# A change to a kernel

A Trainium2 kernel in raw Bass. Each change is traced through the code before it is run; then its result is given, and at the end why.

## The inputs

From the reference program:

~~~python
D_MODEL = 1024
BATCH = 1
SEQ = 256
DEPTH = 2
HEAD_DIM = 64
S5_WIDTH = D_MODEL // 4
S5_GROUP = 16
S5_GROUPS = S5_WIDTH // S5_GROUP
S5_STATE = 64
MOBA_WIDTH = 3 * D_MODEL // 8
MOBA_HEADS = MOBA_WIDTH // HEAD_DIM
GDN_WIDTH = 3 * D_MODEL // 8
GDN_HEADS = GDN_WIDTH // HEAD_DIM
MIX_WIDTH = S5_WIDTH + MOBA_WIDTH + GDN_WIDTH
IN_SIZES = (S5_WIDTH, MOBA_WIDTH, MOBA_WIDTH, MOBA_WIDTH,
            GDN_WIDTH, GDN_WIDTH, GDN_WIDTH, GDN_WIDTH, GDN_HEADS, GDN_HEADS)
IN_COLS = sum(IN_SIZES)
MOBA_BLOCK = 256
MOBA_TOPK = 3
MOBA_QBLOCK = 32
GDN_CHUNK = 64
CONV_WIDTH = 4
D_FF = 7 * D_MODEL // 2
N_EXPERTS = 8
TOP_K = 2
N_DENSE = (DEPTH + 1) // 2
N_MOE = DEPTH // 2
DEEPNORM_ALPHA = (2 * DEPTH) ** 0.25
DEEPNORM_BETA = (8 * DEPTH) ** -0.25
LN_EPS = 1e-5
RMS_EPS = 1e-6
kernel_name = "hymba_s5_moba_gdn_deepnorm_moe"
F32 = jnp.float32
~~~

The reference program's inputs, by name, type and shape:

~~~text
x: float32 [1, 256, 1024]
w_in: float32 [2, 1024, 2956]
w_out: float32 [2, 1024, 1024]
s5_lam_re: float32 [2, 16, 64]
s5_lam_im: float32 [2, 16, 64]
s5_log_dt: float32 [2, 16]
s5_b_re: float32 [2, 16, 64, 16]
s5_b_im: float32 [2, 16, 64, 16]
s5_c_re: float32 [2, 16, 16, 64]
s5_c_im: float32 [2, 16, 16, 64]
s5_d: float32 [2, 16, 16]
s5_glu_w: float32 [2, 256, 256]
s5_glu_b: float32 [2, 256]
gdn_conv_w: float32 [2, 4, 1152]
gdn_a_log: float32 [2, 6]
gdn_dt_bias: float32 [2, 6]
gdn_norm_w: float32 [2, 64]
ln1_g: float32 [2, 1024]
ln1_b: float32 [2, 1024]
ln2_g: float32 [2, 1024]
ln2_b: float32 [2, 1024]
ffn_w_gate: float32 [1, 1024, 3584]
ffn_w_up: float32 [1, 1024, 3584]
ffn_w_down: float32 [1, 3584, 1024]
moe_router: float32 [1, 1024, 8]
moe_w_gate: float32 [1, 8, 1024, 3584]
moe_w_up: float32 [1, 8, 1024, 3584]
moe_w_down: float32 [1, 8, 3584, 1024]
~~~

## The kernel

This version passes the check below. Parts that the changes do not touch are left out, as marked.

~~~python
from contextlib import ExitStack
import numpy as np
import concourse.bass as bass
from concourse import mybir
ALU = mybir.AluOpType
ACT = mybir.ActivationFunctionType
F32 = mybir.dt.float32
F32R = mybir.dt.float32r
I32 = mybir.dt.int32
U32 = mybir.dt.uint32
AX_X = mybir.AxisListType.X
P = 128
D = 1024
T = 256
L = 2
NB = T // P
KT = D // P
S5W, MBW, GDW = 256, 384, 384
HD = 64
NH = 6
CH = 64
NC = T // CH
ST = 8
FF = 3584
FC = FF // 512
NE = 8
ROWS = 17 * P
ALPHA = float((2 * L) ** 0.25)
SCALE = HD ** -0.5
NEG = -1.0e30
C_U, C_Q, C_K, C_V = 0, 256, 640, 1024
C_G, C_Z = 1408, 2560
IN_COLS = 2956
ZAB = IN_COLS - C_Z
WIN = [(0, 512), (512, 512), (1024, 384), (1408, 512), (1920, 512), (2432, 524)]
SLOT = KT * 524
SLOTS = 4
PIECE = 2048
RAWS, PARTS = 7, 3
TOKENS_AT = 16
SEQ = [(w, 0, p) for w in "GU" for p in range(2)]
# ... lines 42 to 44 left out
AT = {key: r for r, key in enumerate(SEQ)}
NP = len(SEQ)
OPENING = SEQ[0:4]
ROUND = SEQ[4:NP - 2] + [(w, FC, p) for w in "GU" for p in range(2)] + SEQ[NP - 2:]
LAST = SEQ[4:]
R0 = len(OPENING)
# ... lines 51 to 53 left out
CO = {n: 128 * i for i, n in enumerate(_names)} | {n: 128 * len(_names) + 64 * i for i, n in enumerate(_halves)}
C_REV = 128 * len(_names) + 64 * len(_halves)
C_EPS6, C_EPS5, C_HPI, C_ONE = C_REV + 8, C_REV + 9, C_REV + 10, C_REV + 11
CW = C_REV + 12
# ... lines 58 to 62 left out
    def put(name, v):
        n = CH if name in _halves else P
        c[:, CO[name]:CO[name] + n] = v
# ... lines 66 to 85 left out
PO, PW = {}, 0
# ... lines 87 to 90 left out
A_XT, A_SLOTS = 0, KT * T
A_ZS = A_SLOTS + SLOTS * SLOT
A_ZF = A_ZS + 12544
A_PHASE = A_ZF + 9248
ARENA = A_PHASE + 2 * ST * T
A_RAW = A_SLOTS
A_XS = A_RAW + RAWS * PIECE
A_HI = A_XS + 2 * D * NB
A_LO = A_HI + PARTS * PIECE
A_HT = A_LO + PARTS * PIECE
A_SG = A_HT + 4096
A_H = A_SG + 1024
A_PK = A_H + 1024
assert A_PK + 1024 <= A_PHASE
O_BP, O_CP, O_M, O_S = 0, 2304, 4352, 8448
O_PT = 8448
O_LA, O_U, O_DT, O_T, O_A, O_MM = 0, 1536, 2304, 3072, 4608, 6144
O_SQ, O_RN, O_TG = 512, 2816, 512
O_Y, O_SIG = 11264, 12032
O_QKV, O_Z = 0, 2304
O_UT, O_QKM, O_MV, O_CIN, O_GW = 3072, 3584, 5120, 5888, 8736
O_KV, O_KG, O_KD, O_UP, O_WT, O_VP, O_O, O_ST = 3072, 4608, 5376, 6144, 6912, 7680, 8448, 3072
def build(nc, x_in, w_in, w_out, consts, params, s5_b, glu_w, ln, wg, wu, wd, mg, mu, md, zeros, xg_rows, y_rows, out):
    ctx = ExitStack()
    with ctx:
        def sb(name, cols, dt=F32):
            return ctx.enter_context(nc.sbuf_tensor(name, [P, cols], dt))
        sems = {}
        def sem(name):
            sems[name] = ctx.enter_context(nc.semaphore(name))
            return sems[name]
        arena = sb("arena", ARENA)
        arena_at = nc.sbuf_base - 4 * ARENA
        def parts(name, at, cols):
            return nc.alloc_sbuf_tensor_at(name, [P, cols], F32R, offset=arena_at + 4 * at)
        x = sb("x", NB * D)[:, :].rearrange("p (b d) -> p b d", b=NB)
# ... lines 127 to 129 left out
        score_rows = sb("score_rows", NH * 3 * P)
        lnrow = score_rows[:, 0:2 * D].rearrange("p (g d) -> p g d", g=2)
        phase = arena[:, A_PHASE:A_PHASE + 2 * ST * T]
        s5s = sb("s5s", 24 * L * ST)
        small = sb("small", 256)
        count_i = sb("count_i", 2, I32)
        row_of = sb("row_of", 4, U32)
        rt = sb("rt", 160)
        ps = ctx.enter_context(nc.psum_tensor("ps", [P, 8, 512], F32))
        def C(name, rows=slice(0, P)):
            return cst[rows, CO[name]:CO[name] + (CH if name in _halves else P)]
        ident = C("ident")
        def slot(s):
            return arena[:, A_SLOTS + s * SLOT:A_SLOTS + (s + 1) * SLOT]
        def zs(o, n):
            return arena[:, A_ZS + o:A_ZS + o + n]
        def zf(o, n):
            return arena[:, A_ZF + o:A_ZF + o + n]
# ... lines 148 to 166 left out
        def by_pair(o):
            return zs(o, 12 * CH).rearrange("p (i c) -> p i c", i=12)
        def kk_col(i):
            return P * (i % 4 if i < 6 else i % 2 if i < 8 else i - 8)
        def chunk_rows(c):
            return slice(CH * c, CH * (c + 1))
        tg, dt_, U, Tm, A = by_pair(O_TG), by_pair(O_DT), by_pair(O_U), by_pair(O_T), by_pair(O_A)
        M = [by_pair(O_MM), by_pair(O_MM + 1536)]
        LA = zs(O_LA, 24 * CH).rearrange("p (i w c) -> p i w c", i=12, w=2)
# ... lines 176 to 183 left out
        S = zf(O_ST, 384).rearrange("p (j e) -> p j e", j=3)
# ... lines 185 to 189 left out
        xs_x = [t[:, :].rearrange("p (k t) -> p k t", k=KT) for t in xs]
        hT_d = [[parts(f"hTd{i}{q}", A_HT + 2048 * i + 1024 * q, 1024) for q in range(2)] for i in range(2)]
        hT_e = [[parts(f"hTe{i}{q}", (A_HT, A_HT + 1024, A_PK)[i] + 512 * q, 512) for q in range(2)] for i in range(3)]
        ye = arena[:, A_HT + 2048:A_HT + 2048 + D]
        xg_in = arena[:, A_HT + 3072:A_HT + 3072 + D]
        pick = score_rows[:, 2 * D:2 * D + T].rearrange("p (b s) -> p b s", b=2)
        y_in = arena[:, A_RAW:A_RAW + 4 * D].rearrange("p (b k d) -> p b k d", b=2, k=2)
        xg = [parts(f"xg{q}", A_XT + D * q, D) for q in range(2)]
        sg = arena[:, A_SG:A_SG + 1024]
        hh = arena[:, A_H:A_H + 1024]
        def sm(a, n):
            return small[:, a:a + n]
        ab = sm(0, 24).rearrange("p (b c) -> p b c", b=2)
# ... lines 203 to 209 left out
        def by_bh(t):
            return t.rearrange("p (r j b) -> p b j r", r=2, j=3)
        slot_loaded = [sem(f"slot_loaded_{s}") for s in range(SLOTS)]
        raw_loaded = [sem(f"raw_loaded_{s}") for s in range(RAWS)]
        hi_ready, lo_ready, piece_used = sem("hi_ready"), sem("lo_ready"), sem("piece_used")
# ... lines 215 to 254 left out
        gate_silu, h_ready, ht_psum, ht_hi, ht_lo, down_part = (
            sem(n) for n in ("gate_silu", "h_ready", "ht_psum", "ht_hi", "ht_lo", "down_part"))
        lg_psum, gate_exp_in, gate_exp, sel_ready, pos_psum, route_ready = (
            sem(n) for n in ("lg_psum", "gate_exp_in", "gate_exp", "sel_ready", "pos_psum", "route_ready"))
        xg_zeroed, rows_ready, x_scattered, x_scaled, xg_loaded = (
            sem(n) for n in ("xg_zeroed", "rows_ready", "x_scattered", "x_scaled", "xg_loaded"))
        xg_psum, xg_hi, xg_lo = (sem(n) for n in ("xg_psum", "xg_hi", "xg_lo"))
        ye_ready, y_stored, y_all = sem("ye_ready"), sem("y_stored"), sem("y_all")
        pick_ready = sem("pick_ready")
        y_gathered = [sem(f"y_gathered_{b}") for b in range(NB)]
        out_ready, out_stored = sem("out_ready"), sem("out_stored")
        dve_step, act_step, pool_step = sem("dve_step"), sem("act_step"), sem("pool_step")
        def at(i, each, n):
            return n if i is None else i * each + (each + n)
        def by_block(q, l=0):
            return ps[:, q if l else (4, 3, 0, 1)[q], :].rearrange("p (k t) -> p k t", k=4)
        AFTER_H = [AT["G", 1, 0]] + [AT["D", j - 1, 0] for j in range(1, FC)]
        def h_bank(j):
            return 4 if j else 0
        class Order:
            def __init__(self, eng, s):
                self.eng, self.s, self.n = eng, s, 0
            def __call__(self, ins):
                ins.then_inc(self.s, 1)
                self.n += 1
            def wait(self):
                if self.n:
                    self.eng.wait_ge(self.s, self.n)
            def then(self, ins):
                self(ins)
                self.wait()
        def in_chunk(l, c):
            c0, n = WIN[c]
            return w_in[l].rearrange("(k p) n -> p k n", p=P)[:, :, c0:c0 + n], KT * n
        def tall(w, j):
            return w.rearrange("(k p) n -> p k n", p=P)[:, 4 * j:4 * (j + 1), :]
        def piece(wg_, wu_, wd_, r):
            w, j, p = SEQ[r] if isinstance(r, int) else r
            if w == "D":
                return wd_.rearrange("(k p) n -> p k n", p=P)[:, 4 * j + 2 * p:4 * j + 2 * p + 2, :]
            return (wg_ if w == "G" else wu_).rearrange("(k p) f -> p k f", p=P)[:, 4 * p:4 * p + 4,
                                                                                 512 * j:512 * (j + 1)]
        def tiles_of(t, w):
            return t[:, 0:PIECE].rearrange("p (k n) -> p k n", k=2 if w == "D" else 4)
        def turned_in(j):
            return 2 if j % FC == 0 else j % 2
        def slot_wide(s, n=512):
            return slot(s)[:, 0:KT * n].rearrange("p (k n) -> p k n", k=KT)
        def slot_tall(s):
            return slot(s)[:, 0:4096].rearrange("p (k n) -> p k n", k=4)
# ... lines 305 to 324 left out
            def first_pieces(l, *w):
                for r in range(RAWS):
                    if r < 4:
                        sp.wait_ge(proj_psum, 13 * l + (10, 10, 13, 13)[r])
                    elif r < 6:
                        sp.wait_ge(wo_used, l + 1)
                    else:
                        sp.wait_ge(res_psum, 4 * (l + 1))
                    sp.dma_start(tiles_of(raw[r], SEQ[r][0]), piece(*w, r)).then_inc(raw_loaded[r], 16)
            def expert_weights(e):
                return [w[0, bass.ds(e, 1)].rearrange("one a b -> (one a) b") for w in (mg, mu, md)]
            def next_piece(r, *w):
                if r != RAWS + 1:
                    sp.wait_ge(lo_ready, r - RAWS + 1 + (r == RAWS))
                sp.dma_start(tiles_of(raw[r % RAWS], SEQ[r][0]), piece(*w, r)).then_inc(raw_loaded[r % RAWS], 16)
            def expert_piece(i, r, own, following):
                w, j, p = (OPENING + ROUND)[r] if r < NP + R0 else ROUND[r - NP - R0]
                later = r >= NP + R0 or j == FC
                if r != RAWS + 1:
                    sp.wait_ge(lo_ready, at(i, NP, r - RAWS + 1 + (r == RAWS)))
                sp.dma_start(tiles_of(raw[r % RAWS], w), piece(*(following if later else own), (w, j % FC, p)))\
                    .then_inc(raw_loaded[r % RAWS], 16)
            def tokens_of(i, turned=None):
                rows = xg_rows[bass.ds(i * P, P), :] if not isinstance(i, int) else xg_rows[i * P:(i + 1) * P, :]
                if turned is not None:
                    sp.wait_ge(xg_psum, turned)
                sp.dma_start(xg_in, rows).then_inc(xg_loaded, 16)
# ... lines 352 to 431 left out
        def _(pool):
            step = Order(pool, pool_step)
            pool.dma_start(cst[:, C_REV:CW], consts[:, C_REV:CW]).then_inc(tail_loaded, 16)
            pool.dma_start(par[:, :], params).then_inc(par_loaded, 16)
            pool.wait_ge(slot_loaded[0], 16)
            pool.dma_start(cst[:, P:C_REV], consts[:, P:C_REV]).then_inc(cst_loaded, 16)
            pool.dma_start(b_mat, s5_b[0]).then_inc(b_loaded, 16)
            pool.dma_start(gw, glu_w[0]).then_inc(glu_loaded, 16)
            for l in range(L):
                if l:
                    pool.wait_ge(piece_used, NP)
                    pool.dma_start(b_mat, s5_b[1]).then_inc(b_loaded, 16)
                    pool.dma_start(gw, glu_w[1]).then_inc(glu_loaded, 16)
                pool.wait_ge(pt_psum, NH * (l + 1))
                pool.dma_start(lnrow, ln[2 * l].partition_broadcast(P)).then_inc(ln_loaded, 16)
                for g in range(3):
                    pool.wait_ge(la_ready, 3 * l + g + 1)
                    ij = slice(4 * g, 4 * g + 4)
                    ins = pool.tensor_tensor(M[1][:, ij, :], LA[:, ij, 1, :],
                                             C("lv1").unsqueeze(1).to_broadcast([P, 4, CH]), ALU.mult)
                    if g < 2:
                        step(ins)
                ins.then_inc(m_ready, 1)
                for v in range(2, 6):
                    if v == 2:
                        pool.wait_ge(t_psum, 3 * (l + 1))
                        pool.wait_ge(u_ready, 3 * (l + 1))
                    if v > 2:
                        pool.wait_ge(a_psum, 15 * l + 3 * (v - 2))
                    pool.tensor_tensor(M[v % 2], LA[:, :, 1, :],
                                       C(f"lv{v}").unsqueeze(1).to_broadcast([P, 12, CH]), ALU.mult)\
                        .then_inc(m_ready, 1)
                pool.wait_ge(x_ready, 2 * NB * l + NB)
                if l == 0:
                    pool.wait_ge(s5_params, 1)
                    phase_table(pool, step, 1)
                    pool.wait_ge(phase_ready, 2)
                pool.dma_start(lnrow, ln[2 * l + 1].partition_broadcast(P)).then_inc(ln_loaded, 16)
            pool.wait_ge(xg_zeroed, 16)
            pool.wait_ge(rows_ready, 1)
            for k in range(2):
                for b in range(NB):
                    pool.indirect_dma_start(xg_rows, bass.IndirectOffsetOnAxis(ap=row_of[:, 2 * k + b:2 * k + b + 1], axis=0),
                                            x[:, b, :], None).then_inc(x_scattered, 16)
            pool.wait_ge(xt_psum, 16)
            pool.wait_ge(x_scattered, 64)
            pool.tensor_scalar(x, x, ALPHA, None, ALU.mult).then_inc(x_scaled, 1)
            pool.wait_ge(y_all, 1)
            for b in range(NB):
                for k in range(2):
                    pool.indirect_dma_start(y_in[:, b, k, :], None, y_rows,
                                            bass.IndirectOffsetOnAxis(ap=row_of[:, 2 * k + b:2 * k + b + 1], axis=0))\
                        .then_inc(y_gathered[b], 16)
        @block.scalar
        def _(act):
            af = nc.scalar.activation
            step = Order(act, act_step)
            def high_part(i, r):
                act.wait_ge(raw_loaded[r % RAWS], at(i, 16 * NP // RAWS, 16 * (r // RAWS + 1)))
                if i is not None or r >= PARTS:
                    act.wait_ge(piece_used, at(i, NP, r - PARTS + 1))
                af(hi[r % PARTS][:, :], raw[r % RAWS], ACT.Copy).then_inc(hi_ready, 1)
            def tokens_high(n):
                act.wait_ge(xg_psum, n)
                af(xg[0][:, :], ps[:, 2:4, :].rearrange("p a n -> p (a n)"), ACT.Copy).then_inc(xg_hi, 1)
            def channel_mixer():
                for r in range(NP):
# ... lines 499 to 501 left out
                    if (w, p) == ("G", 1):
                        act.wait_ge(piece_used, r + 1)
                        if j:
                            act.wait_ge(h_ready, j)
                        af(sg[:, :], ps[:, 4:6, :].rearrange("p a n -> p (a n)"), ACT.Silu).then_inc(gate_silu, 1)
                    if r in AFTER_H:
                        j = AFTER_H.index(r)
                        act.wait_ge(ht_psum, j + 1)
                        bank = h_bank(j)
                        af(hT_d[j % 2][0][:, :], ps[:, bank:bank + 2, :].rearrange("p a n -> p (a n)"), ACT.Copy)\
                            .then_inc(ht_hi, 1)
            def expert(i, entries, r0, more):
                def turned(j):
                    act.wait_ge(ht_psum, at(i, FC, j + 1))
                    af(hT_e[turned_in(j)][0][:, :], ps[:, 6, :], ACT.Copy).then_inc(ht_hi, 1)
                for r, (w, j, p) in enumerate(entries, r0):
                    if (w, j, p) == ("U", FC - 1, 1):
                        act.wait_ge(piece_used, at(i, NP, r + 1))
                        tokens_high(i + 2)
                    if more or r + PARTS < NP:
                        high_part(i, r + PARTS)
                    if (w, p) == ("G", 1):
                        act.wait_ge(piece_used, at(i, NP, r + 1))
                        act.wait_ge(h_ready, at(i, FC, j))
                        af(sg[:, 0:512], ps[:, 4, :], ACT.Silu).then_inc(gate_silu, 1)
                    if (w, p) == ("D", 0) and (more or j < FC - 1):
                        turned(j + 1)
                if entries is OPENING:
                    turned(0)
                    return
                act.wait_ge(y_stored, i * 16 + 16)
                for c in range(2):
                    if c == 0:
                        act.wait_ge(down_part, i + 4)
                    else:
                        act.wait_ge(piece_used, at(i, NP, r0 + len(entries)))
                    af(ye[:, 512 * c:512 * (c + 1)], ps[:, c, :], ACT.Copy).then_inc(ye_ready, 1)
                act.wait_ge(ye_ready, i * 2 + 2)
                rows = y_rows[i * P:(i + 1) * P, :] if isinstance(i, int) else y_rows[bass.ds(i * P, P), :]
                act.dma_start(rows, ye).then_inc(y_stored, 16)
            def experts(first):
                if first:
                    expert(first, OPENING, 0, True)
                with act.Fori(first, first + NE - 1) as i:
                    expert(i, ROUND, R0, True)
                expert(first + NE - 1, LAST, R0, False)
            for l in range(L):
                n_x = 2 * l
                for q in range(2):
                    act.wait_ge(xt_psum, 4 * n_x + q + 1)
                    af(xT[:, 2 * q:2 * q + 2, :], ps[:, q, :], ACT.Copy).then_inc(xt_act, 1)
                if l == 0:
                    act.wait_ge(par_loaded, 16)
# ... lines 555 to 561 left out
                def evac(n, *pairs):
                    act.wait_ge(proj_psum, 13 * l + n + 1)
                    for k, (dst, src) in enumerate(pairs):
                        ins = af(dst, src, ACT.Copy)
                        if k == len(pairs) - 1:
                            ins.then_inc(proj_evac, 1)
                        else:
                            step(ins)
# ... lines 570 to 656 left out
                def norm(n, blocks=range(NB)):
                    for b in blocks:
                        act.wait_ge(ln_var, NB * n + b + 1)
                        af(std[:, b:b + 1], mvar[:, 1:2], ACT.Sqrt, bias=cst[:, C_EPS5:C_EPS5 + 1])\
                            .then_inc(ln_std, 1)
                def row_copy(q):
                    b, k = q // 2, q % 2 * 4
                    act.wait_ge(xt_psum, 12 + q + 1)
                    af(xT[:, k:k + 4, b * P:(b + 1) * P], by_block(q, 1), ACT.Copy).then_inc(xt_act, 1)
                for q in range(4):
                    b, k = q // 2, q % 2 * 4
# ... lines 668 to 673 left out
                    act.wait_ge(xt_psum, 4 * (n_x + 1) + q + 1)
                    af(xs_x[0][:, k:k + 4, b * P:(b + 1) * P], by_block(q, l), ACT.Copy).then_inc(xs_hi, 1)
                if l == 0:
                    channel_mixer()
                    norm(1)
            act.wait_ge(gate_exp_in, 1)
            af(rt[:, 100:102], rt[:, 98:100], ACT.Exp).then_inc(gate_exp, 1)
            high_part(0, PARTS)
            act.wait_ge(piece_used, NP + 2)
            af(sg[:, :], ps[:, 4:6, :].rearrange("p a n -> p (a n)"), ACT.Silu).then_inc(gate_silu, 1)
            high_part(0, PARTS + 1)
# ... lines 685 to 687 left out
            act.wait_ge(ht_psum, FC + 1)
            af(hT_e[turned_in(0)][0][:, :], ps[:, 6, :], ACT.Copy).then_inc(ht_hi, 1)
            experts(0)
            act.wait_ge(route_ready, 1)
            most = act.value_load(count_i[0:1, 0:1], min_val=0, max_val=T)
            with act.If(most > P):
                for r in range(PARTS):
                    high_part(NE, r)
                experts(NE)
            for b in range(NB):
                act.wait_ge(ln_var, NB * 3 + b + 1)
                af(std[:, b:b + 1], mvar[:, 1:2], ACT.Sqrt, bias=cst[:, C_EPS5:C_EPS5 + 1]).then_inc(ln_std, 1)
        @block.vector
        def _(dve):
            v_ = nc.vector
            tt, ts, stt = v_.tensor_tensor, v_.tensor_scalar, v_.scalar_tensor_tensor
            step = Order(dve, dve_step)
            def pc(name, l, n):
                return par[:, PO[name] + l * n:PO[name] + (l + 1) * n]
            def s5_parameters():
                N = L * ST
# ... lines 709 to 724 left out
                step.then(ts(half, half, -float(np.float32(1.5707963)), None, ALU.max))
                stt(ahalf, half, -1.0, half, ALU.mult, ALU.max).then_inc(s5_reduced, 1)
                step.then(ts(w, a, -100.0, 88.0, ALU.max, ALU.min))
                step.then(ts(w, w, 1.0 / 128, None, ALU.mult))
# ... lines 729 to 810 left out
            def s5_recur(l, t):
                mt = halves[t]
                for jj in range(4):
                    r0 = 16 * 20 + 8 * l + 4 * t + jj
                    rad = s5s[:, r0:r0 + 1].to_broadcast([P, T])
                    for k in range(2):
                        step(v_.tensor_tensor_scan(mt[2 * k + 1][:, jj * T:(jj + 1) * T], rad,
                                                   mt[2 * k][:, jj * T:(jj + 1) * T], 0.0, ALU.mult, ALU.add))
                step.wait()
            def s5_turn(l, t):
                mt = halves[t]
                if t == 0:
                    dve.wait_ge(phase_ready, l + 1)
                cs, sn = (a[:, 4 * t:4 * t + 4, :].rearrange("p j t -> p (j t)") for a in (cos_t, sin_t))
                step(tt(mt[0], mt[1], cs, ALU.mult))
                step.then(stt(mt[2], mt[3], -1.0, sn, ALU.mult, ALU.mult))
                step(tt(mt[1], mt[1], sn, ALU.mult))
                tt(mt[3], mt[3], cs, ALU.mult).then_inc(states_ready, 1)
            def norm(n, banks, sum_of, between=None):
                for b in range(NB):
                    dve.wait_ge(ln_loaded, 16 * (n + 1))
                    for c in range(2):
                        xc = x[:, b, 512 * c:512 * (c + 1)]
                        if banks is not None:
                            sum_of(2 * b + c)
                            step.then(stt(xc, xc, ALPHA, ps[:, banks[2 * b + c], :], ALU.mult, ALU.add))
                        step(v_.bn_stats(stats[:, 6 * c:6 * c + 6], xc))
                    if b and between is not None:
                        between()
                    step.wait()
                    if b:
                        dve.wait_ge(ln_std, NB * n + b)
                    v_.bn_aggr(mvar, stats).then_inc(ln_var, 1)
                    dve.wait_ge(ln_var, NB * n + b + 1)
                    step.then(stt(x[:, b, :], x[:, b, :], mvar[:, 0:1], lnrow[:, 0, :], ALU.subtract, ALU.mult))
                    dve.wait_ge(ln_std, NB * n + b + 1)
                    step.then(v_.reciprocal(rstd, std[:, b:b + 1]))
                    s_done = out_ready if n == 3 else x_ready
                    stt(x[:, b, :], x[:, b, :], rstd, lnrow[:, 1, :], ALU.mult, ALU.add).then_inc(s_done, 1)
                    dve.wait_ge(s_done, (0 if n == 3 else NB * n) + b + 1)
            def x_transposed(n, banks):
                for q in range(2, 4):
                    dve.wait_ge(xt_psum, 4 * n + q + 1)
                    v_.tensor_copy(xT[:, 2 * q:2 * q + 2, :], ps[:, banks[q], :]).then_inc(xt_dve, 1)
            def low_part(i, r):
                dve.wait_ge(hi_ready, at(i, NP, r + 1))
                tt(lo[r % PARTS][:, :], raw[r % RAWS], hi[r % PARTS][:, :].bitcast(F32), ALU.subtract)\
                    .then_inc(lo_ready, 1)
            def tokens_low(n):
                dve.wait_ge(xg_hi, n)
                tt(xg[1][:, :], ps[:, 2:4, :].rearrange("p a n -> p (a n)"), xg[0][:, :].bitcast(F32), ALU.subtract)\
                    .then_inc(xg_lo, 1)
            def channel_mixer():
                for r in range(NP):
                    w, j, p = SEQ[r]
                    if (w, p) == ("U", 1):
                        dve.wait_ge(piece_used, r + 1)
                        dve.wait_ge(gate_silu, j + 1)
                        if j:
# ... lines 870 to 873 left out
                    if r in AFTER_H:
                        j = AFTER_H.index(r)
                        dve.wait_ge(ht_hi, j + 1)
                        bank = h_bank(j)
                        tt(hT_d[j % 2][1][:, :], ps[:, bank:bank + 2, :].rearrange("p a n -> p (a n)"),
                           hT_d[j % 2][0][:, :].bitcast(F32), ALU.subtract).then_inc(ht_lo, 1)
            def expert(i, entries, r0, more):
                def turned(j):
                    dve.wait_ge(ht_hi, at(i, FC, j + 1))
                    tt(hT_e[turned_in(j)][1][:, :], ps[:, 6, :], hT_e[turned_in(j)][0][:, :].bitcast(F32), ALU.subtract)\
                        .then_inc(ht_lo, 1)
                for r, (w, j, p) in enumerate(entries, r0):
                    if (w, p) == ("U", 1):
                        dve.wait_ge(piece_used, at(i, NP, r + 1))
                        dve.wait_ge(gate_silu, at(i, FC, j + 1))
                        dve.wait_ge(ht_psum, at(i, FC, j))
                        tt(hh[:, 0:512], ps[:, 5, :], sg[:, 0:512], ALU.mult).then_inc(h_ready, 1)
                    if (w, j, p) == ("U", FC - 1, 1):
                        tokens_low(i + 2)
                    if more or r + PARTS < NP:
                        low_part(i, r + PARTS)
                    if (w, p) == ("D", 0) and (more or j < FC - 1):
                        turned(j + 1)
                if entries is OPENING:
                    turned(0)
            def experts(first):
                if first:
                    expert(first, OPENING, 0, True)
                with dve.Fori(first, first + NE - 1) as i:
                    expert(i, ROUND, R0, True)
                expert(first + NE - 1, LAST, R0, False)
            for l in range(L):
                x_transposed(2 * l, (0, 1, 6, 7))
                if l == 0:
                    dve.wait_ge(par_loaded, 16)
                    s5_parameters()
                    phase_table(v_, step, 0)
# ... lines 911 to 927 left out
                dve.wait_ge(sc_evac, NH * (l + 1))
                step.wait()
                step(v_.tensor_reduce(nmax[:, 0:6], sc[:, :, 0:P], AX_X, ALU.max))
                step.then(v_.tensor_reduce(nmax[:, 6:12], sc[:, :, P:3 * P], AX_X, ALU.max))
                ts(nmax, nmax, -1.0, None, ALU.mult).then_inc(sc_max, 1)
                convolve(l, 2)
                s5_rotate(l, 1)
# ... lines 935 to 1000 left out
                def by_decay(dst, by):
                    h4 = "p (j r d) -> p j r d"
                    for b in range(NB):
                        step(tt(dst[:, b, :].rearrange(h4, j=3, r=2), kv[:, 0, b, :].rearrange(h4, j=3, r=2),
                                by_bh(by)[:, b].unsqueeze(3).to_broadcast([P, 3, 2, HD]), ALU.mult))
# ... lines 1006 to 1029 left out
                def mixed(b):
                    dve.wait_ge(ot_psum, NB * l + b + 1)
                    v_.tensor_copy(xT[:, 5:8, b * P:(b + 1) * P],
                                   ps[:, 3 + b, 0:384].rearrange("p (j t) -> p j t", j=3)).then_inc(mix_ready, 1)
# ... lines 1034 to 1085 left out
                def xs_low(b):
                    for q in (2 * b, 2 * b + 1):
                        part = slice(q % 2 * 4, q % 2 * 4 + 4)
                        dve.wait_ge(xs_hi, 4 * l + q + 1)
                        tt(xs_x[1][:, part, b * P:(b + 1) * P], by_block(q, l),
                           xs_x[0][:, part, b * P:(b + 1) * P].bitcast(F32), ALU.subtract).then_inc(xs_lo, 1)
# ... lines 1092 to 1101 left out
            def r8(a, n=16):
                return rt[:, a:a + n].rearrange("p (b e) -> p b e", b=2)
# ... lines 1104 to 1107 left out
            def b8(a):
                return a.unsqueeze(2).to_broadcast([P, 2, NE])
            dve.wait_ge(lg_psum, 1)
            step.then(v_.tensor_copy(lg, ps[:, 0, 0:16].rearrange("p (b e) -> p b e", b=2)))
            def first_max(src, m, one_hot):
                step.then(v_.tensor_reduce(m, src, AX_X, ALU.max))
                step.then(tt(t8, src, b8(m), ALU.is_equal))
                step.then(tt(t8, t8, rev, ALU.mult))
                step.then(v_.tensor_reduce(g1, t8, AX_X, ALU.max))
                step.then(tt(one_hot, rev, b8(g1), ALU.is_equal))
# ... lines 1118 to 1136 left out
            step(ts(row_of[:, 0:2], m1, float(P * NE), None, ALU.add))
            ts(row_of[:, 2:4], m2, float(P * NE), None, ALU.add).then_inc(rows_ready, 1)
            r1, r2 = rt[:, 110:112], rt[:, 112:114]
            step(ts(r1, m1, float(P * NE), None, ALU.add))
            step.then(ts(r2, m2, float(P * NE), None, ALU.add))
            for b in range(NB):
                step.then(ts(pick[:, b, :], C("iota"), r1[:, b:b + 1], None, ALU.is_equal))
                ins = stt(pick[:, b, :], C("iota"), r2[:, b:b + 1], pick[:, b, :], ALU.is_equal, ALU.add)
                if b:
                    ins.then_inc(pick_ready, 1)
                else:
                    step(ins)
            step.wait()
            dve.wait_ge(rows_ready, 1)
            step.then(v_.tensor_reduce(m1[:, 0:1], ps[:, 1, 16:24], AX_X, ALU.max))
            v_.tensor_copy(count_i[:, 0:1], m1[:, 0:1]).then_inc(route_ready, 1)
            dve.wait_ge(route_ready, 1)
            low_part(0, PARTS)
            most = dve.value_load(count_i[0:1, 0:1], min_val=0, max_val=T)
            low_part(0, PARTS + 1)
            dve.wait_ge(piece_used, NP + 4)
            dve.wait_ge(gate_silu, FC + 1)
            tt(hh[:, :], ps[:, 6:8, :].rearrange("p a n -> p (a n)"), sg[:, :], ALU.mult).then_inc(h_ready, 1)
            low_part(0, PARTS + 2)
            tokens_low(1)
            low_part(0, PARTS + 3)
            dve.wait_ge(ht_hi, FC + 1)
            tt(hT_e[turned_in(0)][1][:, :], ps[:, 6, :], hT_e[turned_in(0)][0][:, :].bitcast(F32), ALU.subtract)\
                .then_inc(ht_lo, 1)
            experts(0)
            dve.wait_ge(y_stored, 16 * (NE + 1))
            with dve.If(most > P):
                for r in range(PARTS):
                    low_part(NE, r)
                experts(NE)
                dve.wait_ge(y_stored, 16 * (2 * NE + 1))
            v_.memset(m1, 0.0).then_inc(y_all, 1)
            dve.wait_ge(x_scaled, 1)
            for b in range(NB):
                dve.wait_ge(y_gathered[b], 32)
                step.then(stt(x[:, b, :], y_in[:, b, 0, :], g1[:, b:b + 1], x[:, b, :], ALU.mult, ALU.add))
                step.then(stt(x[:, b, :], y_in[:, b, 1, :], g2[:, b:b + 1], x[:, b, :], ALU.mult, ALU.add))
            norm(3, None, None)
        @block.tensor
        def _(pe):
            mm, tr = nc.tensor.matmul, nc.tensor.transpose
            def chunk(l, c):
                pe.wait_ge(slot_loaded[c % SLOTS], 16 * (2 * l + c // SLOTS + 1))
# ... lines 1185 to 1202 left out
            def features(bank, col, w, c0, last=None):
                for k in range(KT):
                    ins = mm(ps[:, bank, col:col + T], w[:, k, c0:c0 + P], xT[:, k, :], start=(k == 0),
                             stop=(k == KT - 1))
                return ins
            def tokens(bank, n, w, c0, b):
                for k in range(KT):
                    ins = mm(ps[:, bank, 0:n], xT[:, k, b * P:(b + 1) * P], w[:, k, c0:c0 + n], start=(k == 0),
                             stop=(k == KT - 1))
                return ins
            PRODUCTS = ((0, hi), (1, hi), (0, lo))
            def tokens_turned(n, loaded):
                pe.wait_ge(xg_loaded, loaded)
                if n is not None:
                    pe.wait_ge(xg_lo, n)
                for k in range(KT):
                    ins = tr(ps[:, 2 + k // 4, (k % 4) * P:(k % 4 + 1) * P], xg_in[:, k * P:(k + 1) * P], ident)
                ins.then_inc(xg_psum, 1)
            def inward(w, j, p, r, b, nb, tok, nt):
                for k in range(4):
                    kk = 4 * p + k
                    for n, (a, part) in enumerate(PRODUCTS):
                        ins = mm(ps[:, (4 if w == "G" else 4 + nb) + b, :],
                                 tok[a][:, kk * nt + b * P:kk * nt + (b + 1) * P],
                                 tiles_of(part[r % PARTS], w)[:, k, :], start=(kk == 0 and n == 0),
                                 stop=(kk == KT - 1 and n == 2))
                return ins
            def outward(j, p, r, b, c, hT):
                for q in range(2):
                    h0 = 512 * b + P * (2 * p + q)
                    for n, (a, part) in enumerate(PRODUCTS):
                        ins = mm(ps[:, 2 * b + c, :], hT[a][:, h0:h0 + P],
                                 tiles_of(part[r % PARTS], "D")[:, q, 512 * c:512 * (c + 1)],
                                 start=(j == 0 and p == 0 and q == 0 and n == 0),
                                 stop=(j == FC - 1 and p == 1 and q == 1 and n == 2))
                return ins
            def channel_mixer():
                for r in range(NP):
# ... lines 1241 to 1280 left out
                    if r in AFTER_H:
# ... lines 1282 to 1287 left out
                        ins.then_inc(ht_psum, 1)
            def expert(i, entries, r0, more):
                def turn(j):
                    pe.wait_ge(h_ready, at(i, FC, j + 1))
                    pe.wait_ge(ht_lo, at(i, FC, j))
                    for q in range(4):
                        ins = tr(ps[:, 6, q * P:(q + 1) * P], hh[:, q * P:(q + 1) * P], ident)
                    ins.then_inc(ht_psum, 1)
                for r, (w, j, p) in enumerate(entries, r0):
                    pe.wait_ge(lo_ready, at(i, NP, r + 1))
                    if (w, p) == ("G", 0):
                        if j % FC == 0:
                            pe.wait_ge(xg_hi, i + 1 + j // FC)
                            pe.wait_ge(xg_lo, i + 1 + j // FC)
                        pe.wait_ge(gate_silu, at(i, FC, j))
                    if (w, p) == ("U", 0):
                        pe.wait_ge(h_ready, at(i, FC, j))
                    if (w, p) == ("D", 0):
                        pe.wait_ge(ht_lo, at(i, FC, j + 1))
                    if w != "D":
                        ins = inward(w, j, p, r, 0, 1, xg, P)
                    else:
                        for c in range(2):
                            ins = outward(j, p, r, 0, c, hT_e[turned_in(j)])
                            if (j, p, c) == (FC - 1, 1, 0):
                                ins.then_inc(down_part, 1)
                    ins.then_inc(piece_used, 1)
                    if (w, p) == ("D", 0) and (more or j < FC - 1):
                        turn(j + 1)
                    if (w, j, p) == ("U", FC - 1, 0):
                        tokens_turned(i + 1, i * 16 + 32)
                if entries is OPENING:
                    turn(0)
            def experts(first):
                if first:
                    expert(first, OPENING, 0, True)
                with pe.Fori(first, first + NE - 1) as i:
                    expert(i, ROUND, R0, True)
                expert(first + NE - 1, LAST, R0, False)
            pe.wait_ge(ident_loaded, 16)
            for l in range(L):
                transpose_x(2 * l, (0, 1, 6, 7))
                w = [slot_wide(c % SLOTS, WIN[c][1]) for c in range(len(WIN))]
                if l == 0:
                    pe.wait_ge(half_loaded, 16)
# ... lines 1333 to 1345 left out
                def s5_in(t):
                    for r in range(2):
                        for jj, bank in enumerate(((6, 7, 0, 1), (6, 7, 2, 3))[t]):
                            rows = slice(32 * jj, 32 * jj + 32)
                            ins = mm(ps[:, bank, r * T:(r + 1) * T], b_mat[rows, t, r, :], uT[rows, t, :], start=True,
                                     stop=True)
                    ins.then_inc(bu_psum, 1)
# ... lines 1353 to 1528 left out
                def project(k, bank_at, first, final):
                    b, c = divmod(bank_at, 2)
                    return mm(ps[:, (0, 1, 2, 5)[bank_at], :], xT[:, k, b * P:(b + 1) * P],
                              wo[k // 4][:, k % 4, 512 * c:512 * (c + 1)], start=first, stop=final)
# ... lines 1533 to 1589 left out
            def first_inward(r, b):
                pe.wait_ge(lo_ready, NP + r + 1)
                pe.wait_ge(xs_lo, 4 + 2 * (b + 1))
                return inward(*SEQ[r], r, b, NB, xs, T)
# ... lines 1594 to 1611 left out
            mm(ps[:, 1, 16:24], C("ones"), sel_[:, 0:8], start=True, stop=False)
            mm(ps[:, 1, 16:24], C("ones"), sel_[:, 8:16], start=False, stop=True).then_inc(pos_psum, 1)
            first_inward(0, 1).then_inc(piece_used, 1)
            first_inward(1, 1).then_inc(piece_used, 1)
            for r in (2, 3):
                first_inward(r, 0)
                first_inward(r, 1).then_inc(piece_used, 1)
            tokens_turned(None, 16)
            pe.wait_ge(h_ready, FC + 1)
            pe.wait_ge(pick_ready, 1)
            for q in range(4):
                for b in range(NB):
                    ins = mm(ps[:, 6, q * P:(q + 1) * P], hh[:, 512 * b + q * P:512 * b + (q + 1) * P], pick[:, b, :],
                             start=(b == 0), stop=(b == 1))
            ins.then_inc(ht_psum, 1)
            pe.wait_ge(xg_hi, 1)
            pe.wait_ge(xg_lo, 1)
            experts(0)
            pe.wait_ge(route_ready, 1)
            most = pe.value_load(count_i[0:1, 0:1], min_val=0, max_val=T)
            with pe.If(most > P):
                experts(NE)
def tiles(a):
    return np.moveaxis(a.reshape(*a.shape[:-1], a.shape[-1] // P, P), -1, 0)
def kernel(x, w_in, w_out, s5_lam_re, s5_lam_im, s5_log_dt, s5_b_re, s5_b_im, s5_c_re, s5_c_im, s5_d, s5_glu_w,
           s5_glu_b, gdn_conv_w, gdn_a_log, gdn_dt_bias, gdn_norm_w, ln1_g, ln1_b, ln2_g, ln2_b, ffn_w_gate,
           ffn_w_up, ffn_w_down, moe_router, moe_w_gate, moe_w_up, moe_w_down):
    import concourse.bacc as bacc
# ... lines 1640 to 1644 left out
    G, N, Q = 16, 64, 16
# ... lines 1646 to 1675 left out
    for name in order:
        a = np.ascontiguousarray(arr[name])
        sent[f"in_{name}"] = a
        args.append(nc.dram_tensor(f"in_{name}", a.shape, mybir.dt.from_np(a.dtype), kind="ExternalInput").ap())
    for name in ("xg_rows", "y_rows"):
        args.append(nc.dram_tensor(name, (ROWS, D), F32, kind="Internal").ap())
    out = nc.dram_tensor("out_0", (1, T, D), F32, kind="ExternalOutput").ap()
# ... lines 1683 to 1686 left out
~~~

## The check

Each version is built for the chip and then run in the instruction-level simulator with its race detector on. The run must end, and the outputs must be finite and agree with the reference within bounds. A version can fail by a data race, a semaphore race, a deadlock, NaN or inf, wrong values, a read of memory that it has not written, or a refusal by the build. The simulator fills memory that was never written with NaN and refuses most reads of bytes that still belong to an earlier tile.

## Change 1, to the kernel above

~~~diff
--- before.py
+++ after.py
@@ -133,7 +133,7 @@
         s5s = sb("s5s", 24 * L * ST)
         small = sb("small", 256)
         count_i = sb("count_i", 2, I32)
-        row_of = sb("row_of", 4, U32)
+        row_of = sb("row_of", 8, U32)
         rt = sb("rt", 160)
         ps = ctx.enter_context(nc.psum_tensor("ps", [P, 8, 512], F32))
         def C(name, rows=slice(0, P)):
@@ -193,7 +193,9 @@
         ye = arena[:, A_HT + 2048:A_HT + 2048 + D]
         xg_in = arena[:, A_HT + 3072:A_HT + 3072 + D]
         pick = score_rows[:, 2 * D:2 * D + T].rearrange("p (b s) -> p b s", b=2)
-        y_in = arena[:, A_RAW:A_RAW + 4 * D].rearrange("p (b k d) -> p b k d", b=2, k=2)
+        y_in, y_in2 = (arena[:, a:a + 4 * D].rearrange("p (b k d) -> p b k d", b=2, k=2) for a in (A_XS, A_RAW))
+        last_y = [parts(f"last_y{q}", a, D) for q, a in enumerate((A_HT + 1024, A_H))]
+        pickT = parts("pickT", A_SG + 512, T)
         xg = [parts(f"xg{q}", A_XT + D * q, D) for q in range(2)]
         sg = arena[:, A_SG:A_SG + 1024]
         hh = arena[:, A_H:A_H + 1024]
@@ -260,7 +262,10 @@
             sem(n) for n in ("xg_zeroed", "rows_ready", "x_scattered", "x_scaled", "xg_loaded"))
         xg_psum, xg_hi, xg_lo = (sem(n) for n in ("xg_psum", "xg_hi", "xg_lo"))
         ye_ready, y_stored, y_all = sem("ye_ready"), sem("y_stored"), sem("y_all")
-        pick_ready = sem("pick_ready")
+        pick_ready, rows2_ready = sem("pick_ready"), sem("rows2_ready")
+        pick_psum, pickT_ready = sem("pick_psum"), sem("pickT_ready")
+        last_hi, last_lo, cb_psum, cb_used = sem("last_hi"), sem("last_lo"), sem("cb_psum"), sem("cb_used")
+        y_more = [sem(f"y_more_{b}") for b in range(NB)]
         y_gathered = [sem(f"y_gathered_{b}") for b in range(NB)]
         out_ready, out_stored = sem("out_ready"), sem("out_stored")
         dve_step, act_step, pool_step = sem("dve_step"), sem("act_step"), sem("pool_step")
@@ -476,12 +481,21 @@
             pool.wait_ge(xt_psum, 16)
             pool.wait_ge(x_scattered, 64)
             pool.tensor_scalar(x, x, ALPHA, None, ALU.mult).then_inc(x_scaled, 1)
-            pool.wait_ge(y_all, 1)
+            pool.wait_ge(y_stored, 16 * NE)
             for b in range(NB):
                 for k in range(2):
                     pool.indirect_dma_start(y_in[:, b, k, :], None, y_rows,
                                             bass.IndirectOffsetOnAxis(ap=row_of[:, 2 * k + b:2 * k + b + 1], axis=0))\
                         .then_inc(y_gathered[b], 16)
+            pool.wait_ge(rows2_ready, 1)
+            pool.wait_ge(y_all, 1)
+            for b in range(NB):
+                for k in range(2):
+                    pool.indirect_dma_start(y_in2[:, b, k, :], None, y_rows,
+                                            bass.IndirectOffsetOnAxis(ap=row_of[:, 4 + 2 * k + b:5 + 2 * k + b], axis=0))\
+                        .then_inc(y_more[b], 16)
+            for b in range(NB):
+                pool.wait_ge(y_more[b], 32)
         @block.scalar
         def _(act):
             af = nc.scalar.activation
@@ -510,7 +524,7 @@
                         bank = h_bank(j)
                         af(hT_d[j % 2][0][:, :], ps[:, bank:bank + 2, :].rearrange("p a n -> p (a n)"), ACT.Copy)\
                             .then_inc(ht_hi, 1)
-            def expert(i, entries, r0, more):
+            def expert(i, entries, r0, more, combined=False):
                 def turned(j):
                     act.wait_ge(ht_psum, at(i, FC, j + 1))
                     af(hT_e[turned_in(j)][0][:, :], ps[:, 6, :], ACT.Copy).then_inc(ht_hi, 1)
@@ -529,9 +543,18 @@
                 if entries is OPENING:
                     turned(0)
                     return
+                if combined:
+                    for c in range(2):
+                        if c == 0:
+                            act.wait_ge(down_part, i + 4)
+                        else:
+                            act.wait_ge(piece_used, at(i, NP, r0 + len(entries)))
+                        af(last_y[0][:, 512 * c:512 * (c + 1)], ps[:, c, :], ACT.Copy).then_inc(last_hi, 1)
                 act.wait_ge(y_stored, i * 16 + 16)
                 for c in range(2):
-                    if c == 0:
+                    if combined:
+                        act.wait_ge(last_lo, c + 1)
+                    elif c == 0:
                         act.wait_ge(down_part, i + 4)
                     else:
                         act.wait_ge(piece_used, at(i, NP, r0 + len(entries)))
@@ -544,7 +567,10 @@
                     expert(first, OPENING, 0, True)
                 with act.Fori(first, first + NE - 1) as i:
                     expert(i, ROUND, R0, True)
-                expert(first + NE - 1, LAST, R0, False)
+                if first == 0:
+                    act.wait_ge(pick_psum, 1)
+                    af(pickT[:, :], ps[:, 7, 0:T], ACT.Copy).then_inc(pickT_ready, 1)
+                expert(first + NE - 1, LAST, R0, False, first == 0)
             for l in range(L):
                 n_x = 2 * l
                 for q in range(2):
@@ -694,6 +720,7 @@
                 for r in range(PARTS):
                     high_part(NE, r)
                 experts(NE)
+            act.wait_ge(y_stored, 16 * (NE + 1))
             for b in range(NB):
                 act.wait_ge(ln_var, NB * 3 + b + 1)
                 af(std[:, b:b + 1], mvar[:, 1:2], ACT.Sqrt, bias=cst[:, C_EPS5:C_EPS5 + 1]).then_inc(ln_std, 1)
@@ -877,7 +904,7 @@
                         bank = h_bank(j)
                         tt(hT_d[j % 2][1][:, :], ps[:, bank:bank + 2, :].rearrange("p a n -> p (a n)"),
                            hT_d[j % 2][0][:, :].bitcast(F32), ALU.subtract).then_inc(ht_lo, 1)
-            def expert(i, entries, r0, more):
+            def expert(i, entries, r0, more, combined=False):
                 def turned(j):
                     dve.wait_ge(ht_hi, at(i, FC, j + 1))
                     tt(hT_e[turned_in(j)][1][:, :], ps[:, 6, :], hT_e[turned_in(j)][0][:, :].bitcast(F32), ALU.subtract)\
@@ -892,6 +919,11 @@
                         tokens_low(i + 2)
                     if more or r + PARTS < NP:
                         low_part(i, r + PARTS)
+                    if combined and r in (17, 21, 25, 29):
+                        b, k = divmod((r - 17) // 4, 2)
+                        dve.wait_ge(x_scaled, 1)
+                        dve.wait_ge(y_gathered[b], 32)
+                        step.then(stt(x[:, b, :], y_in[:, b, k, :], (g1, g2)[k][:, b:b + 1], x[:, b, :], ALU.mult, ALU.add))
                     if (w, p) == ("D", 0) and (more or j < FC - 1):
                         turned(j + 1)
                 if entries is OPENING:
@@ -901,7 +933,7 @@
                     expert(first, OPENING, 0, True)
                 with dve.Fori(first, first + NE - 1) as i:
                     expert(i, ROUND, R0, True)
-                expert(first + NE - 1, LAST, R0, False)
+                expert(first + NE - 1, LAST, R0, False, first == 0)
             for l in range(L):
                 x_transposed(2 * l, (0, 1, 6, 7))
                 if l == 0:
@@ -1163,19 +1195,48 @@
             dve.wait_ge(ht_hi, FC + 1)
             tt(hT_e[turned_in(0)][1][:, :], ps[:, 6, :], hT_e[turned_in(0)][0][:, :].bitcast(F32), ALU.subtract)\
                 .then_inc(ht_lo, 1)
+            comb_last, own = rt[:, 114:116], rt[:, 116:118]
+            step(tt(own, oh1[:, :, NE - 1], g1, ALU.mult))
+            step(tt(comb_last, oh2[:, :, NE - 1], g2, ALU.mult))
+            for k, r_ in enumerate((r1, r2)):
+                step.then(ts(rt[:, 118 + 2 * k:120 + 2 * k], r_, -float(P * (NE - 1)), None, ALU.add))
+                step(ts(rt[:, 122 + 2 * k:124 + 2 * k], r_, float(P * NE), float(2 * P * NE), ALU.is_lt, ALU.mult))
+            step.then(tt(comb_last, comb_last, own, ALU.add))
+            for b in range(NB):
+                step.then(ts(pick[:, b, :], C("iota"), rt[:, 118 + b:119 + b], None, ALU.is_equal))
+                ins = stt(pick[:, b, :], C("iota"), rt[:, 120 + b:121 + b], pick[:, b, :], ALU.is_equal, ALU.add)
+                if b:
+                    ins.then_inc(pick_ready, 1)
+                else:
+                    step(ins)
+            for k, r_ in enumerate((r1, r2)):
+                step.then(tt(rt[:, 126 + 2 * k:128 + 2 * k], r_, rt[:, 122 + 2 * k:124 + 2 * k], ALU.max))
+            step(v_.tensor_copy(row_of[:, 4:6], rt[:, 126:128]))
+            v_.tensor_copy(row_of[:, 6:8], rt[:, 128:130]).then_inc(rows2_ready, 1)
             experts(0)
-            dve.wait_ge(y_stored, 16 * (NE + 1))
+            for c in range(2):
+                dve.wait_ge(last_hi, c + 1)
+                tt(last_y[1][:, 512 * c:512 * (c + 1)], ps[:, c, :], last_y[0][:, 512 * c:512 * (c + 1)].bitcast(F32),
+                   ALU.subtract).then_inc(last_lo, 1)
+            step.wait()
+            for b in range(NB):
+                for c in range(2):
+                    xc = x[:, b, 512 * c:512 * (c + 1)]
+                    dve.wait_ge(cb_psum, 2 * b + c + 1)
+                    stt(xc, ps[:, 2 + 2 * b + c, :], comb_last[:, b:b + 1], xc, ALU.mult, ALU.add).then_inc(cb_used, 1)
             with dve.If(most > P):
                 for r in range(PARTS):
                     low_part(NE, r)
                 experts(NE)
                 dve.wait_ge(y_stored, 16 * (2 * NE + 1))
-            v_.memset(m1, 0.0).then_inc(y_all, 1)
-            dve.wait_ge(x_scaled, 1)
-            for b in range(NB):
-                dve.wait_ge(y_gathered[b], 32)
-                step.then(stt(x[:, b, :], y_in[:, b, 0, :], g1[:, b:b + 1], x[:, b, :], ALU.mult, ALU.add))
-                step.then(stt(x[:, b, :], y_in[:, b, 1, :], g2[:, b:b + 1], x[:, b, :], ALU.mult, ALU.add))
+                dve.wait_ge(cb_used, 2 * NB)
+                v_.memset(m1, 0.0).then_inc(y_all, 1)
+                for b in range(NB):
+                    dve.wait_ge(y_more[b], 32)
+                    step.then(stt(x[:, b, :], y_in2[:, b, 0, :], g1[:, b:b + 1], x[:, b, :], ALU.mult, ALU.add))
+                    step.then(stt(x[:, b, :], y_in2[:, b, 1, :], g2[:, b:b + 1], x[:, b, :], ALU.mult, ALU.add))
+            dve.wait_ge(cb_used, 2 * NB)
+            v_.memset(m2, 0.0).then_inc(y_all, 1)
             norm(3, None, None)
         @block.tensor
         def _(pe):
@@ -1323,6 +1384,11 @@
                     expert(first, OPENING, 0, True)
                 with pe.Fori(first, first + NE - 1) as i:
                     expert(i, ROUND, R0, True)
+                if first == 0:
+                    pe.wait_ge(pick_ready, 2)
+                    for b in range(NB):
+                        ins = tr(ps[:, 7, b * P:(b + 1) * P], pick[:, b, :], ident)
+                    ins.then_inc(pick_psum, 1)
                 expert(first + NE - 1, LAST, R0, False)
             pe.wait_ge(ident_loaded, 16)
             for l in range(L):
@@ -1627,9 +1693,20 @@
             pe.wait_ge(xg_hi, 1)
             pe.wait_ge(xg_lo, 1)
             experts(0)
+            pe.wait_ge(pickT_ready, 1)
+            pe.wait_ge(xg_lo, NE + 1)
+            for b in range(NB):
+                for c in range(2):
+                    if b == 0:
+                        pe.wait_ge(last_lo, c + 1)
+                    for q in range(2):
+                        ins = mm(ps[:, 2 + 2 * b + c, :], pickT[:, b * P:(b + 1) * P],
+                                 last_y[q][:, 512 * c:512 * (c + 1)], start=(q == 0), stop=(q == 1))
+                    ins.then_inc(cb_psum, 1)
             pe.wait_ge(route_ready, 1)
             most = pe.value_load(count_i[0:1, 0:1], min_val=0, max_val=T)
             with pe.If(most > P):
+                pe.wait_ge(cb_used, 2 * NB)
                 experts(NE)
 def tiles(a):
     return np.moveaxis(a.reshape(*a.shape[:-1], a.shape[-1] // P, P), -1, 0)
~~~

### Trace

1. Inventory in diff order.
 - `row_of` grows from 4 to 8 U32 columns.
 - `y_in` moves to A_XS, `y_in2` takes A_RAW, and `last_y` (A_HT+1024, A_H) and `pickT` (A_SG+512) are new.
 - New semaphores: rows2_ready, pick_psum, pickT_ready, last_hi, last_lo, cb_psum, cb_used, y_more.
 - Pool: first gather gated by `y_stored >= 16*NE`, second gather by rows2_ready and y_all, then waits on y_more.
 - ACT: `combined` evacuation into `last_y[0]`, a copy of bank 7 to `pickT`, and a late wait on y_stored.
 - DVE: `combined` additions at r = 17, 21, 25, 29; a new pick and second row indices; low halves of last_y; four combines from banks 2 to 5; more work inside `dve.If`.
 - PE: transposes of pick into bank 7, combine matmuls into banks 2 to 5, a cb_used wait inside `pe.If`.

2. Arena in floats: A_RAW=2048, A_XS=16384, A_HI=20480, A_LO=26624, A_HT=32768, A_SG=36864, A_H=37888, A_PK=38912. `y_in` is 16384 to 20480, exactly the `xs` region. Its last readers are `first_inward` on PE, before `experts(0)`. The gather needs stores of seven experts, which come after those matmuls. Closed by `pool.wait_ge(y_stored, 16 * NE)`.

3. y_stored counts. Expert i waits `i * 16 + 16` before its store, so a base of 16 exists from an unprinted line. After expert 6 the value is 16+112=128=16*NE. Can the first gather race with expert 7's store into rows 896 to 1023? With `combined`, ACT's `ye` copies wait `last_lo`. DVE issues those after its whole last expert, where r=17 and r=25 wait `y_gathered[0]` and `y_gathered[1]` at 32. The store waits `ye_ready`. Both gathers have therefore landed before the store starts, and they see the old content of expert 7's rows.

4. That old content must be finite and zero. The initial y_stored increment and the `zeros` argument fit a clearing of y_rows, but the line is not printed, so this stays open and carries no weight.

5. Is expert 7 counted once? `comb_last` is g1 or g2 where the one-hot names NE-1, applied to banks 2 to 5. `pick` compares iota with r-896, so it matches only slots 0 to 127 of expert 7. The second indices are max(r, 2048 if r<1024), so 2048 unless the row is in the overflow pass. Consistent, provided the cleared rows of step 4.

6. Overlays. `last_y[0]` at 33792 to 34816 is `hT_e[1]`. turned_in(5)=1, turned_in(6)=0, so j=5 is its last user, and PE finished it before the D, 6, 1 matmul that raises down_part. The Trainium skill says matmuls complete in program order. `last_y[1]` at A_H is `hh`, last read by turn(6), earlier still. `pickT` at 37376 to 37632 is in the upper half of `sg`, last read by the opening multiply; h_ready closes it.

7. Rewriting `pick`: the old one is read by PE before ht_psum FC+1, and DVE has waited `ht_hi` FC+1, which ACT raises after that ht_psum. It closes. PE waits `pick_ready` 2 before transposing.

8. PSUM. Bank 7 was last read by the opening DVE multiply, already waited through h_ready. Banks 2 and 3 hold the next tokens, transposed even in the last expert: tokens_low(7+2) raises xg_lo to 9=NE+1, which PE waits. Bank 4's silu and bank 5's multiply precede turn(6). Banks 0 and 1 are not overwritten before `last_lo`: ACT re-reads them for `ye`, while DVE may read the other one. For c=0, DVE reads bank 0 after last_hi 1 while ACT reads bank 1. The second `ye` group waits last_lo 1 for bank 0 and 2 for bank 1, so DVE is finished with each. No bank is shared at once.

9. Combine: out[token, d] = pickT[slot, token].T @ last_y[slot, d], K=128, N=512, one bank each, start at q=0. Operands are F32R written by engines. `stt` reads one PSUM input and one SBUF input plus a [P,1] scalar, legal.

10. Second gather against expert 7's store: DVE no longer waits y_stored 16*(NE+1) before y_all, so the two can overlap in time. The indices are at least 1024 while the store covers 896 to 1023, so the bytes differ. A detector that takes the whole tensor would object, but the four x scatters into `xg_rows`, issued with no waits between them, suggest that real rows count. Possible only.

11. Now the step counter. `Order.__call__` does `ins.then_inc(self.s, 1)` and `self.n += 1` in Python; `wait` emits `wait_ge(self.s, self.n)`. The old `dve.If(most > P)` body held low_part, experts(NE) and a wait, none of which use `step`. The new body holds, for b in 0 and 1, two `step.then(stt(x..., y_in2...))`. That is four increments of dve_step that exist only when the branch runs, while self.n grows by 4 at trace time either way.

12. Branch not taken. Let n0 be the count at the If. The chip has dve_step=n0. The m2 memset runs and raises y_all. Then `norm(3, None, None)`, b=0: two `step(v_.bn_stats(...))` bring self.n to n0+4+2 and the chip to n0+2. `step.wait()` asks for n0+6. Only this queue raises dve_step, so the wait never passes. ln_var stays short, ACT waits on it, out_ready never rises.

13. Branch taken: the four run, the count is n0+6 and the wait passes. Is it taken? `most` is the largest expert count; 256 tokens with top 2 of 8 gives 64 on average, and the branch needs above 128. With ordinary drawn weights that is unlikely, though the inputs are not fully visible.

14. Does anything repair the count? No else-branch follows, and before that wait no other increment of dve_step than those two of `bn_stats`. `cb_used` (4 by DVE in order) and `y_all` (1 or 2, waited at 1) cause no trouble. PE's wait inside its If needs 4, reached earlier.

15. Ranking: the unbalanced dve_step wait is certain whenever no expert exceeds 128 tokens, and is met after the experts finish. The y_rows overlap and the unprinted clearing are only possible. The forecast is a hang in the final norm on DVE.

Verdict before the run: it deadlocks (chance of passing: 12 in 100).

### Result

The version deadlocked.

~~~text
DeadlockException: Deadlock detected!
simulate(): machine quiescent with 9 timeline(s) still parked — deadlock:
  Core 0: DVE waits for an instruction of its own.
  The program has branches, so an instruction said to be still to come may never run.
  Core 0: DVE is stuck at I-4862 (BNStatsAggregate, kernel.py:870): dve_step (Sem252) is 474 and must be >= 478. DVE I-4864 (TensorScalarPtr, kernel.py:872) would add 1, but comes 1 instruction after this wait, on the same engine; 5 more instructions would add to it.
  Core 0: PE is stuck at I-10836 (EventSemaphore, just after kernel.py:1295): barrier_Pool_Activation_PE_DVE_SP_release (Sem97) is 0 and must be >= 1. PL I-10843 (EventSemaphore) would add 4, but comes 1 instruction after I-10842, where PL is stuck.
  Core 0: PL is stuck at I-10842 (EventSemaphore): barrier_Pool_Activation_PE_DVE_SP_gather (Sem96) is 1 and must be >= 4. ACT I-10833 (Drain, just after kernel.py:726) would add 1, but comes 3 instructions after I-2725, where ACT is stuck; 2 more instructions would add to it.
  Core 0: SP is stuck at I-985 (DMACopy, kernel.py:398): out_ready (Sem250) is 0 and must be >= 1. DVE I-4869 (TensorScalarPtr, kernel.py:876) would add 1, but comes 4 instructions after I-4862, where DVE is stuck; 1 more instruction would add to
~~~

## Trying a fix

Steps 11 and 12 already found this fault. DVE stands at `bn_aggr` in `norm` with `dve_step` 474 against 478: the gap of 4 is the four `step.then` calls on `y_in2`, counted at trace time inside `dve.If` but skipped at run time.

~~~diff
--- before.py
+++ after.py
@@ -1234,6 +1234,8 @@
                 for b in range(NB):
                     dve.wait_ge(y_more[b], 32)
-                    step.then(stt(x[:, b, :], y_in2[:, b, 0, :], g1[:, b:b + 1], x[:, b, :], ALU.mult, ALU.add))
-                    step.then(stt(x[:, b, :], y_in2[:, b, 1, :], g2[:, b:b + 1], x[:, b, :], ALU.mult, ALU.add))
+                    for k in range(2):
+                        stt(x[:, b, :], y_in2[:, b, k, :], (g1, g2)[k][:, b:b + 1], x[:, b, :], ALU.mult, ALU.add)\
+                            .then_inc(cb_used, 1)
+                        dve.wait_ge(cb_used, 2 * NB + 2 * b + k + 1)
             dve.wait_ge(cb_used, 2 * NB)
             v_.memset(m2, 0.0).then_inc(y_all, 1)
~~~

The branch now counts its four additions on `cb_used`, from 5 to 8, so `dve_step` has the same count on both paths. Each addition is still waited for, and the other `cb_used` waits ask for only 4, whose increments precede the new ones. The main risk is what the hang hid: the first gather reads expert 7's rows before they are stored, and their clearing is likely but not printed. The second gather may also overlap that store. Chance of passing: 85 in 100.

The patched version passed the check.

The run confirms that the build, the skipped branch and the final norm now complete with values in bounds; the overflow branch is not shown to have run, and the patched version was not run on a chip. The patch cures the fault and gives up nothing: each addition in the branch was already waited for. A semaphore of its own for these four additions would serve as well. The forecast's clearing of expert 7's rows rests on left-out lines.

## Why change 1 failed

The deciding rule is that a wait which always executes must not count increments that only one path of a runtime branch makes. It follows from `Order`, which counts in Python while the program is built, and from the message.

In the original kernel the additions of the gathered rows stood after the If and always ran, so the two counts stayed equal. The Trainium skill's hang guide names unsatisfiable semaphore waits as a cause, so a chip would hang too.

The trace in hindsight. Steps 11 and 12 decided it, and they hold; with their n0+2 held and n0+6 required, n0 is 472.

Step 13's judgement that the branch is skipped rested on typical draws; the shortfall bears it out. Steps 3 and 4 leaned on left-out lines for the base of 16 in `y_stored` and the clearing of `y_rows`. Step 10's overlap of the second gather with expert 7's store is also possible in the patched version, and the checker raised nothing there; whether the two actually overlapped is not shown. Nothing printed shows the taken branch being run.

To carry over. When instructions move into a runtime branch, check whether their increments feed a semaphore whose expected count is kept at build time and waited on after the branch. The count must hold on the skipped path as well.
